# A change to a kernel

A Trainium2 kernel in raw Bass. Each change is traced through the code before it is run; then its result is given, and at the end why.

## The inputs

From the reference program:

~~~python
D_MODEL = 1024
BATCH = 1
SEQ = 512
DEPTH = 1
D_MIX = D_MODEL
RMS_EPS = 1e-6
MLSTM_HEADS = 4
MLSTM_DQK = 128
MLSTM_DV = 128
MLSTM_CHUNK = 64
MLA_HEADS = 4
MLA_Q_RANK = 256
MLA_KV_RANK = 128
MLA_NOPE = 128
MLA_ROPE = 64
MLA_DV = 128
MLA_DQK = MLA_NOPE + MLA_ROPE
ATTN_Q_BLOCK = 128
ROPE_THETA = 10000.0
PEER_HEADS = 8
PEER_N_KEYS = 128
PEER_N_EXPERTS = PEER_N_KEYS * PEER_N_KEYS
PEER_D_KEY = 256
PEER_TOPK = 16
PEER_TOKEN_BLOCK = 128
IN_SPLITS = (
    MLSTM_HEADS * MLSTM_DQK,
    MLSTM_HEADS * MLSTM_DQK,
    MLSTM_HEADS * MLSTM_DV,
    MLSTM_HEADS * MLSTM_DV,
    MLSTM_HEADS,
    MLSTM_HEADS,
    MLA_Q_RANK,
    MLA_KV_RANK,
    MLA_ROPE,
)
D_IN = sum(IN_SPLITS)
kernel_name = 'hybrid_mlstm_mla_peer_layer'
_drawn_inputs = setup_inputs
def setup_inputs(seed: int = 0) -> dict:
    key = jax.random.key(seed)
    ks = jax.random.split(key, 24)
    f32 = jnp.float32
    def normal(k, shape, scale):
        return jax.random.normal(k, shape, f32) * scale
    def gain(k, shape):
        return 1.0 + 0.02 * jax.random.normal(k, shape, f32)
    x = jax.random.normal(ks[0], (BATCH, SEQ, D_MODEL), f32)
    offsets = jax.random.randint(ks[1], (BATCH, 1), 0, 1024, dtype=jnp.int32)
    positions = (offsets + jnp.arange(SEQ, dtype=jnp.int32)[None, :]).astype(jnp.int32)
    return {
        'x': x,
        'positions': positions,
        'attn_norm_g': gain(ks[2], (DEPTH, D_MODEL)),
        'w_in': normal(ks[3], (DEPTH, D_MODEL, D_IN), D_MODEL ** -0.5),
        'b_igate': normal(ks[4], (DEPTH, MLSTM_HEADS), 0.1),
        'b_fgate': jnp.linspace(3.0, 6.0, MLSTM_HEADS, dtype=f32)[None, :] + normal(ks[5], (DEPTH, MLSTM_HEADS), 0.1),
        'mlstm_norm_g': gain(ks[6], (DEPTH, MLSTM_HEADS * MLSTM_DV)),
        'cq_norm_g': gain(ks[7], (DEPTH, MLA_Q_RANK)),
        'w_uq': normal(ks[8], (DEPTH, MLA_Q_RANK, MLA_HEADS * MLA_DQK), MLA_Q_RANK ** -0.5),
        'ckv_norm_g': gain(ks[9], (DEPTH, MLA_KV_RANK)),
        'w_ukv': normal(ks[10], (DEPTH, MLA_KV_RANK, MLA_HEADS * (MLA_NOPE + MLA_DV)), MLA_KV_RANK ** -0.5),
        'q_norm_g': gain(ks[11], (DEPTH, MLA_DQK)),
        'k_norm_g': gain(ks[12], (DEPTH, MLA_DQK)),
        'w_out': normal(ks[13], (DEPTH, D_MIX, D_MODEL), D_MIX ** -0.5),
        'ffn_norm_g': gain(ks[14], (DEPTH, D_MODEL)),
        'peer_w_q': normal(ks[15], (DEPTH, D_MODEL, PEER_HEADS * PEER_D_KEY), D_MODEL ** -0.5),
        'peer_keys_1': normal(ks[16], (DEPTH, PEER_N_KEYS, PEER_D_KEY // 2), (PEER_D_KEY // 2) ** -0.5),
        'peer_keys_2': normal(ks[17], (DEPTH, PEER_N_KEYS, PEER_D_KEY // 2), (PEER_D_KEY // 2) ** -0.5),
        'peer_u': normal(ks[18], (DEPTH, PEER_N_EXPERTS, D_MODEL), D_MODEL ** -0.5),
        'peer_v': normal(ks[19], (DEPTH, PEER_N_EXPERTS, D_MODEL), PEER_HEADS ** -0.5),
    }
def setup_inputs(seed=0):
    import zlib
    import numpy as np
    out = dict(_drawn_inputs(seed))
    spreads = {}
    factors = {'b_igate': 64.0,
     'mlstm_norm_g': 26.317,
     'cq_norm_g': 6.922,
     'ckv_norm_g': 5.536,
     'q_norm_g': 6.882,
     'k_norm_g': 6.886,
     'ffn_norm_g': 8.0}
    for name, (base, spread) in spreads.items():
        noise = np.random.default_rng([zlib.crc32(name.encode()), seed]).standard_normal(out[name].shape)
        drawn = base * np.exp(spread * noise) if base else spread * noise
        out[name] = jnp.asarray(drawn.astype(out[name].dtype))
    for name, factor in factors.items():
        out[name] = (out[name] * factor).astype(out[name].dtype)
    return out
~~~

## The kernel

This version passes the check below. Parts that the changes do not touch are left out, as marked.

~~~python
import itertools
from contextlib import ExitStack
import concourse.bass as bass
import numpy as np
from concourse import mybir
F32 = mybir.dt.float32
F32R = mybir.dt.float32r
I32 = mybir.dt.int32
U32 = mybir.dt.uint32
ALU = mybir.AluOpType
ACT = mybir.ActivationFunctionType
AX_X = mybir.AxisListType.X
P = 128
D = 1024
S = 512
TB = S // P
KD = D // P
H = 4
DH = 128
ROPE = 64
HALF = ROPE // 2
DQK = DH + ROPE
QR, KVR = 256, 128
D_IN = 4 * H * DH + 2 * H + QR + KVR + ROPE
COL_G = 4 * H * DH
NW = D_IN - COL_G
N_Q = 2 * H
N_KV = N_Q + QR
N_KR = N_KV + KVR
UNIT = 2 * DH
UNITS = COL_G // UNIT
EPS = 1e-6
PH = 8
NK = 128
TOPK = 16
NEG = -1e30
LOWEST = -3.0e38
TWO_PI = 2.0 * np.pi
MAGIC = 1.5 * 2.0**23
RUNS = []
# ... lines 41 to 49 left out
CAND = _pos
C_ID, C_IOTA, C_MIN, C_NEG, C_FREQ, C_GQ, C_GK = 0, 128, 256, 384, 512, 544, 736
C_OFF = 928
C_W = 960
PACK = float(2**15)
V_ATT, V_ML, V_CQ, V_CKV, V_BI, V_BF = 0, 8, 12, 14, 15, 16
V_W = 17
E_BLOCKS = NK
GROUP = 4
PAIR = 2 * GROUP
V_RING = 8
GROUPS = E_BLOCKS // GROUP
KEPT = 3
SAVED = E_BLOCKS - KEPT * GROUP
ND = S - P
NE = 32
NA = ND - NE
T1 = P + NE
SLOTS = PH * TOPK
CHUNK = 32
CHUNKS = NA // CHUNK
BATCH = 4
BATCHES = NA // BATCH
PRE_BODY, PRE_TRIPS = 4, 18
MAIN_BODY, MAIN_TRIPS = 8, 6
OH_RING = 4
RING = 4
MAIN_BATCHES = 16
PER_BLOCK = 3 * KD
PER_BATCH = MAIN_BODY * PER_BLOCK // MAIN_BATCHES
BATCHES_IN = [(2 * j, 2 * j + 1) for j in range(MAIN_BODY)]
PRE = PRE_BODY * PRE_TRIPS
POST = PRE + MAIN_BODY * MAIN_TRIPS
POOL_FIRST, SHARE_FROM = 16, 20
Z_BANKS = 2
POST_ADDS = 1
LEAD = 3
assert E_BLOCKS - POST == 2 * RING and PRE_BODY == RING and MAIN_BODY % RING == 0
assert MAIN_BATCHES * MAIN_TRIPS >= BATCHES > MAIN_BATCHES * (MAIN_TRIPS - 1) and MAIN_BATCHES * BATCH == 2 * CHUNK
EXP_TRIP, TRI_TRIP = PRE_TRIPS - 3, PRE_TRIPS - 2
NORM_AT, TAB_AT = 62, 68
SHARED = list(range(SHARE_FROM, POST, 2))
DOTS = [""] * POST + ["aa"] * 4 + [""] * 4
for _n in range(POST):
    if _n + 2 in SHARED:
        DOTS[_n] = "aa"
for _n in [*range(PRE - 25, PRE, 2), *range(PRE + 1, PRE + 32, 2), PRE + 4, PRE + 14, PRE + 24]:
    DOTS[_n] += "b"
for _n in [*range(PRE - 14, PRE, 4), *range(PRE + 32, POST)]:
    DOTS[_n] += "a"
U_DOTS = SLOTS + NE
GATHERS = 2 * U_DOTS
for _n in range(POST + 4, E_BLOCKS):
    DOTS[_n] = "w" * POST_ADDS
ALL_DOTS = "".join(DOTS)
# ... lines 105 to 107 left out
ORDER = [(kind, ALL_DOTS[:x].count(kind)) for x, kind in enumerate(ALL_DOTS)]
def dots_before(n):
    return len("".join(DOTS[:n]))
DOTS_PRE = dots_before(PRE)
GELU_TRIP = 4
ADDS_LEFT = GATHERS - dots_before(E_BLOCKS)
ADD_GROUPS = GROUPS - 2
def adds_of(g):
    return g * ADDS_LEFT // ADD_GROUPS - (g - 1) * ADDS_LEFT // ADD_GROUPS if g <= ADD_GROUPS else 0
assert "b" not in "".join(DOTS[PRE + GELU_TRIP * MAIN_BODY:])
PIECE_SIZE = 1800
CHOOSE_SIZES = (400, 2400, 1000, 3100, 1000, 1900, 600, 3350, 3350, 3350, 3350, 200, 400, 700)
Y_BANKS = (4, 5, 6, 7, 2, 3, 0, 1)
LAG_T, LAG_V = 3, 5
def attention_units():
    return [(h, t) for h in range(H) for t in (0, 1, 2, 3)]
# ... lines 124 to 162 left out
JOBS = front_jobs()
INDEX = {name: n for n, (name, _) in enumerate(JOBS)}
ENGINE_OF = dict(JOBS)
NTH = {name: sum(e == eng for _, e in JOBS[: n + 1]) for n, (name, eng) in enumerate(JOBS)}
D_OFF = [0, 512, 896, 1152]
D_ALL = 1280
MID = 11
WO_AT = 5
LAST_OF_UNIT = [(n, h) for n in ("mq", "mk") for h in (1, 3)] + [(n, i, TB - 1) for n in ("mv", "mo") for i in (0, 1)]
def build(nc, a):
    ctx = ExitStack()
    with ctx:
        base = 16512
        def at(name, kb, shape, dt=F32):
            return nc.alloc_sbuf_tensor_at(name, shape, dt, offset=base + int(kb * 1024))
        def sem(name):
            return ctx.enter_context(nc.semaphore(name))
        fence = ctx.enter_context(nc.sbuf_tensor("whole_sbuf", [P, (212800 // 4)], F32))
        ps = ctx.enter_context(nc.psum_tensor("banks", [P, 8, 512], F32))
# ... lines 182 to 288 left out
        ROW_KB = {kb: at(f"rows_{kb}", kb, [P, D]) for kb in (110, 114, 195, 199, 38, 42, 46, 50, 162, 118, 122, 126, 130, 34, 177)}
        WIDE, MAIN, POST_KB, LATE = (110, 114, 195, 199, 38, 42, 46, 50), (110, 114, 195, 199), (162, 110, 114), (118, 122, 126, 130, 34, 177)
        U_WIDE = DOTS_PRE // len(WIDE) * len(WIDE)
        POST_TURNS = 3
        U_LATE = U_DOTS + POST_TURNS * len(POST_KB)
        U_SLOT = [WIDE[s % len(WIDE)] if s < U_WIDE else MAIN[s % len(MAIN)] if s < U_DOTS
                  else POST_KB[(s - U_DOTS) % len(POST_KB)] if s < U_LATE
                  else (LATE + POST_KB)[(s - U_LATE) % (len(POST_KB) + len(LATE))] for s in range(len(ORDER))]
        U_ROWS = len(WIDE)
        U_NTH = [U_SLOT[:s].count(U_SLOT[s]) for s in range(len(ORDER))]
        U_BEFORE = [max([x for x in range(s) if U_SLOT[x] == U_SLOT[s]], default=None) for s in range(len(ORDER))]
        V_KB = (62, 66, 38, 42, 46, 50, 54, 58)
# ... lines 301 to 313 left out
        act_d = nc.dram_tensor("act_scratch", [GROUPS, P, GROUP, NA], F32).ap()
        h2x_d = nc.dram_tensor("h2x_scratch", [NE, D], F32).ap()
        gate_d = nc.dram_tensor("gate_scratch", [NK // PAIR, P, CHUNKS, PAIR, CHUNK], F32).ap()
# ... lines 317 to 386 left out
        act_ready = sem("act_ready")
# ... lines 388 to 401 left out
        w_ready = sem("w_ready")
# ... lines 403 to 422 left out
        def bank(job):
            return ps[:, INDEX[job] % 8, :]
        def arrived(eng, job):
            eng.wait_ge(bank_done, INDEX[job] + 1)
        def emptied(eng, job):
            eng.wait_ge(freed[ENGINE_OF[job]], NTH[job])
        def free(ins, job):
            ins.then_inc(freed[ENGINE_OF[job]], 1)
        def gate_bank(b):
            return ps[:, 4 + b % 4, :].rearrange("p (w n) -> p w n", w=BATCH)
        def lo_slot(n):
            return n % 4 if n < POST else n % 2
        def wait_ulo(eng, i, base, body):
            if isinstance(i, int):
# ... lines 437 to 449 left out
        def staged_at(b):
            chunk, t0 = divmod(b * BATCH, CHUNK)
            return stage[chunk][:, :, t0:t0 + BATCH]
        block = ctx.enter_context(nc.Block())
        @block.sync
        def _(sp):
            w_v = a["w_in"].rearrange("(k p) n -> p k n", p=P)
            def load_unit(r):
                if r >= 3:
                    sp.wait_ge(wilo_ready, r - 2)
                sp.dma_start(wi_raw[:, r % 3, :, :], w_v[:, :, r * UNIT:(r + 1) * UNIT]).then_inc(wi_in[r % 3], 16)
# ... lines 461 to 494 left out
            def load_u(n, j):
                sp.dma_start(u_raw[:, j % 4, :, :],
                             a["uT"][bass.ds(n, 1)].rearrange("o p k e -> (o p) k e")).then_inc(u_in[j % 4], 16)
# ... lines 498 to 502 left out
            def save_act(n, j, g):
                sp.wait_ge(act_ready, n + 1)
                sp.dma_start(act_d[bass.ds(g, 1), :, j % GROUP, :].rearrange("o p t -> (o p) t"),
                             act_out[:, j % RING, :]).then_inc(act_saved[j % RING], 16)
            def pre(i):
                for j in range(PRE_BODY):
                    n = i * PRE_BODY + j
                    wait_ulo(sp, i, j, PRE_BODY)
                    load_u(n + 4, j)
                    if not (isinstance(n, int) and n < 2):
                        save_act(n - 2, j + 2, i * (PRE_BODY // GROUP) + (j - 2) // GROUP)
# ... lines 514 to 522 left out
            def save_gates(i, chunk):
                sp.wait_ge(gate_staged, i * MAIN_BATCHES + (chunk + 1) * CHUNK // BATCH)
                sp.dma_start(gate_d[:, :, bass.ds(i * 2 + chunk, 1)].rearrange("g p o n t -> p g (o n t)"),
                             stage[chunk][:].rearrange("p (g n) t -> p g (n t)", n=PAIR)).then_inc(gate_saved[chunk], 16)
            def main(i, last=False):
                for j in range(MAIN_BODY):
                    n = i * MAIN_BODY + (PRE + j)
                    wait_ulo(sp, i, PRE + j, MAIN_BODY)
                    load_u(n + 4, j)
                    if not isinstance(n, int) or n - 2 < SAVED:
                        save_act(n - 2, j + 2, i * (MAIN_BODY // GROUP) + (PRE + j - 2) // GROUP)
                    if j == MAIN_BODY // 2 + 1 and not last:
                        save_gates(i, 0)
                    if j == 1 and not (isinstance(i, int) and i == 0):
                        save_gates(i - 1, 1)
# ... lines 538 to 544 left out
            def load_v(pair, m):
                sp.dma_start(v_pairs[m][:].rearrange("p n d -> p (n d)"),
                             a["v_pairs"][bass.ds(pair, 1)].rearrange("o p n d -> (o p) (n d)")).then_inc(v_in[m], 16)
            def load_act(g, q):
                sp.dma_start(act_in[q][:], act_d[bass.ds(g, 1)].rearrange("o p n t -> (o p) n t")
                             ).then_inc(actg_in[q], 16)
            def load_pair(pair, m):
                sp.dma_start(gate_pairs[m][:].rearrange("p c n t -> p (c n t)"),
                             gate_d[bass.ds(pair, 1)].rearrange("o p c n t -> (o p) (c n t)")
                             ).then_inc(pairs_in[m], 16)
            def half_pair(pair, half):
                return gate_d[pair, :, :, half * GROUP:(half + 1) * GROUP, :].rearrange("p c n t -> p c (n t)")
            def post_load_u(n):
                wait_ulo(sp, 0, n, 1)
                load_u(n + 4, n % 4)
            post_load_u(POST)
            save_gates(MAIN_TRIPS - 1, 0)
            post_load_u(POST + 1)
            sp.wait_ge(z_done, POST)
            load_v(SAVED // 2, 0)
            post_load_u(POST + 2)
            post_load_u(POST + 3)
            for q in range(RING):
                sp.wait_ge(act_saved[q], 16 * SAVED // RING)
# ... lines 569 to 612 left out
        def _(pool):
            def split_unit(r):
                pool.wait_ge(wihi_ready, r + 1)
                if r == 0:
                    pool.wait_ge(wihi_half, 1)
                nc.gpsimd.tensor_tensor(wi_lo[:, r % 2, :, :], wi_raw[:, r % 3, :, :],
                                        wi_hi[:, r % 2, :, :].bitcast(F32), ALU.subtract).then_inc(wilo_ready, 1)
            nc.gpsimd.memset(ones_sq[:], 1.0).then_inc(rr_ready, 1)
            def scale_heads(rows, last):
                emptied(pool, ("rr",))
                emptied(pool, last)
                nc.gpsimd.tensor_tensor(rows[:], rows[:], r_row[:].unsqueeze(1).to_broadcast([P, H, S]), ALU.mult
                                        ).then_inc(mqk_scaled, 1)
# ... lines 626 to 634 left out
            def over_width(ap):
                u = ap.rearrange("p (t h) -> p t h", h=H).unsqueeze(3)
                return u.to_broadcast([P, TB, H, DH])
# ... lines 638 to 647 left out
            def split_out(k):
                pool.wait_ge(wohi_ready, k + 1)
                nc.gpsimd.tensor_tensor(wo_lo[:, k, :], w_out[:, k, :], wo_hi[k].bitcast(F32),
                                        ALU.subtract).then_inc(wolo_ready, 1)
# ... lines 652 to 660 left out
            for h in range(PH):
                pool.wait_ge(wqhi_ready, h + 1)
                nc.gpsimd.tensor_tensor(wq_lo[h % 2][:], wq_raw[h % 3][:], wq_hi[h % 2][:].bitcast(F32),
                                        ALU.subtract).then_inc(wqlo_ready, 1)
            def split_u(n):
                pool.wait_ge(uhi_ready, n + 1)
                if n == 3:
                    arrived(pool, ("qry", PH - 1, 1))
                nc.gpsimd.tensor_tensor(u_lo[:, n % 4, :, :], u_raw[:, n % 4, :, :],
                                        u_hi[:, n % 4, :, :].bitcast(F32), ALU.subtract).then_inc(ulo_pool, 1)
# ... lines 671 to 689 left out
            for n in range(POOL_FIRST):
                split_u(n)
            pool.wait_ge(idx_ready, 1)
            s = 0
            for n in range(len(DOTS)):
# ... lines 695 to 697 left out
                if n + 2 in SHARED:
                    pool.wait_ge(share_open, SHARED.index(n + 2) + 1)
                    split_u(n + 2)
            while s < len(ORDER):
                gather_u(s)
                s += 1
        @block.scalar
        def _(act):
            roots = [0]
            def root(cols):
                roots[0] += 1
                act.wait_ge(var_ready, roots[0])
                nc.scalar.activation(cols, cols, ACT.Sqrt).then_inc(root_ready, 1)
            def copy(out, src):
                return nc.scalar.activation(out, src, ACT.Copy)
            def round_unit(r):
                act.wait_ge(wi_in[r % 3], r // 3 * 16 + 16)
                if r >= 2:
                    arrived(act, LAST_OF_UNIT[r - 2])
                copy(wi_hi[:, r % 2, :, :], wi_raw[:, r % 3, :, :]).then_inc(wihi_ready, 1)
# ... lines 718 to 768 left out
            def take_v(i, t):
                j = ("mv", i, t)
                arrived(act, j)
                free(nc.scalar.activation(v_aug[:, t, 2 * i:2 * i + 2, 0:DH],
                                          bank(j)[:, 0:UNIT].rearrange("p (h d) -> p h d", h=2), ACT.Copy,
                                          scale=stat[:, 2, t:t + 1]), j)
# ... lines 775 to 844 left out
                    nc.scalar.activation(mix_hi[:, k, :], bank(j), ACT.Copy).then_inc(mixhi_ready, 1)
            def take_h2(t):
                for i in range(2):
                    j = ("h2T", t, i)
                    arrived(act, j)
                    nc.scalar.activation(h2_hi[:, 4 * i:4 * i + 4, t * P:(t + 1) * P],
                                         bank(j).rearrange("p (k t) -> p k t", k=4), ACT.Copy
                                         ).then_inc(h2hi_ready, 1)
            def round_q(h):
                act.wait_ge(wq_in[h % 3], h // 3 * 16 + 16)
                if h >= 2:
                    arrived(act, ("qry", h - 2, 1))
                copy(wq_hi[h % 2][:], wq_raw[h % 3][:]).then_inc(wqhi_ready, 1)
            for t in range(TB):
                if t:
                    take_h2(t - 1)
                act.wait_ge(x2_ready, 2 * t + 2)
                if t == 3:
                    act.wait_ge(h2x_saved, 16)
                nc.scalar.activation(h2_nat[:, H2_SLOT[t], :], x_res[:, t, :], ACT.Square,
                                     accum_out=stat[:, 10, t:t + 1]).then_inc(x2_sq, 1)
                act.wait_ge(x2_sq, t + 1)
                root(stat[:, 11, t:t + 1])
                if t == 1:
                    act.wait_ge(mixed_ready, 1)
                    round_q(0)
            take_h2(TB - 1)
            arrived(act, ("out", TB - 1, 1))
            round_q(1)
            def u_arrived(n, j):
                act.wait_ge(u_in[j], n // 4 * 16 + 16 if isinstance(n, int) else (n - j) * 4 + 16)
            def round_u(n, j, first=False):
                u_arrived(n, j % 4)
                if not first:
                    act.wait_ge(z_done, n - 3)
                nc.scalar.activation(u_hi[:, j % 4, :, :], u_raw[:, j % 4, :, :], ACT.Copy).then_inc(uhi_ready, 1)
            for h in range(PH):
                for s in range(2):
                    j = ("qry", h, s)
                    n = 2 * h + s
                    arrived(act, j)
                    if n >= 4:
                        arrived(act, ("s12", (n - 3) // 2, 1))
                    free(copy(qryT[:, n % 3, :], bank(j)), j)
                if h + 2 < PH:
                    round_q(h + 2)
                if h == PH - 2:
                    round_u(0, 0, True)
            for n in range(1, LEAD):
                round_u(n, n, True)
            for j in (2, 3):
                emptied(act, JOBS[(len(JOBS) - 1) // 8 * 8 + j][0])
            nc.scalar.activation(h2_first, h2_nat[:, 0, :], ACT.Copy).then_inc(h2_placed, 1)
            def gelu(n, j, first=False):
                act.wait_ge(z_done, n + 1)
                if isinstance(n, int) and n >= SAVED:
                    nc.scalar.activation(act_kept[:, n - SAVED, :], ps[:, j % Z_BANKS, 0:NA], ACT.Gelu
                                         ).then_inc(act_ready, 1)
                    return
                if not first:
                    act.wait_ge(act_saved[j % RING], (n - j % RING) * (16 // RING))
                nc.scalar.activation(act_out[:, j % RING, :], ps[:, j % Z_BANKS, 0:NA], ACT.Gelu).then_inc(act_ready, 1)
            def trip(i, exp_after=None):
                for j in range(PRE_BODY):
                    n = i * PRE_BODY + j
                    round_u(n + LEAD, j + LEAD, isinstance(n, int) and n + LEAD < RING)
                    gelu(n, j, isinstance(i, int) and i == 0)
                    if j == exp_after:
                        act.wait_ge(gate_pre, TB)
                        nc.scalar.activation(sc_v[:], sc_v[:], ACT.Exp).then_inc(gate_exp, 1)
            trip(0)
            with act.Fori(1, EXP_TRIP) as i:
                trip(i)
            trip(EXP_TRIP, exp_after=1)
            with act.Fori(EXP_TRIP + 1, PRE_TRIPS) as i:
                trip(i)
            round_u(PRE + LEAD, LEAD)
            act.wait_ge(dot_done, U_WIDE)
            def take_gates(i, b, first):
                act.wait_ge(gate_done, i * MAIN_BATCHES + (b + 1))
                if b * BATCH % CHUNK == 0 and not first:
                    act.wait_ge(gate_saved[b * BATCH // CHUNK], i * 16)
                nc.scalar.activation(staged_at(b), gate_bank(b).rearrange("p w n -> p n w"), ACT.Copy).then_inc(gate_staged, 1)
            def token(i, b, w):
                return i * (MAIN_BATCHES * BATCH) + (b * BATCH + w + NE)
            def one_hot(i, b):
                slot, m = b % OH_RING, i * (MAIN_BATCHES // 2) + (b // 2)
                for w in range(BATCH):
                    at_t = tab[:, 2, bass.ds(token(i, b, w), 1)]
                    nc.scalar.activation(oh2[:, slot, w, :], iota, ACT.Square, bias=at_t, scale=-1.0
                                         ).then_inc(oh_square, 1)
                act.wait_ge(oh_square, m * BATCH + BATCH)
                nc.scalar.activation(oh2[:, slot, :, :], oh2[:, slot, :, :], ACT.Relu, bias=1.0, scale=-1.0
                                     ).then_inc(oh_scalar, 1)
            act.wait_ge(tab_ready, 1)
            one_hot(0, 1)
            def main(i, first=False, last=False):
                for j in range(MAIN_BODY):
                    n = i * MAIN_BODY + (PRE + j)
                    if not last or i * MAIN_BATCHES + 2 * j < BATCHES:
                        take_gates(i, 2 * j, first)
                    if not last or i * MAIN_BATCHES + 2 * j + 3 < BATCHES:
                        one_hot(i, 2 * j + 3)
                    round_u(n + LEAD + 1, j + LEAD + 1)
                    gelu(n, j)
                    if not last or i * MAIN_BATCHES + 2 * j + 1 < BATCHES:
                        take_gates(i, 2 * j + 1, first)
                    if isinstance(i, int) and i == GELU_TRIP and j == 2:
                        act.wait_ge(dot_done, dots_before(PRE + GELU_TRIP * MAIN_BODY))
                        nc.scalar.activation(z1[:], z1[:], ACT.Gelu).then_inc(z1_ready, 1)
            main(0, True)
            with act.Fori(1, GELU_TRIP) as i:
                main(i)
            main(GELU_TRIP)
            main(MAIN_TRIPS - 1, last=True)
            def round_v(x, turn):
                act.wait_ge(v_in[x // 2], turn * 16 + 16)
                nc.scalar.activation(v_hi[x][:], v_raw[x], ACT.Copy).then_inc(vhi_ready, 1)
            def round_w(g, q, first=False):
                act.wait_ge(w_ready, g + 1)
                if not first:
                    act.wait_ge(v_done, (g - 1) * GROUP)
                nc.scalar.activation(w_hi[q][:], w32[:], ACT.Copy).then_inc(whi_ready, 1)
            def round_group(g, q, turn, first=False):
                round_v(q * GROUP, turn)
                round_w(g, q, first)
                for j in range(1, GROUP):
                    round_v(q * GROUP + j, turn)
            for j in range(2 * RING):
                n = POST + j
                if n + LEAD + 1 < E_BLOCKS:
                    round_u(n + LEAD + 1, j + LEAD + 1)
                gelu(n, j)
                if j in (2, 3):
                    for b in range(2 * j - 4, 2 * j - 2):
                        round_v(b, 0)
                if j == 4:
                    round_w(0, 0, True)
                if j == 2 * RING - 1:
                    act.wait_ge(dot_done, U_DOTS)
                    nc.scalar.activation(z0[:], z0[:], ACT.Gelu).then_inc(z0_ready, 1)
            act.wait_ge(z_done, E_BLOCKS)
            round_group(1, 1, 0, True)
            with act.Fori(1, GROUPS // 2) as i:
                for q in range(2):
                    round_group(i * 2 + q, q, i)
            for c in range(KD):
                act.wait_ge(y_done, c + 1)
                copy(yT[:, c, :], ps[:, Y_BANKS[c], 0:ND]).then_inc(yT_ready, 1)
        @block.vector
        def _(dve):
            steps = [0]
            def step(ins):
                steps[0] += 1
                ins.then_inc(dve_step, 1)
            def settle():
                dve.wait_ge(dve_step, steps[0])
            roots = [0]
            def variance(sums_ap, n, var):
                nc.vector.tensor_scalar(var, sums_ap, 1.0 / n, EPS, ALU.mult, ALU.add).then_inc(var_ready, 1)
            def inverse(var, out):
                roots[0] += 1
                dve.wait_ge(root_ready, roots[0])
                step(nc.vector.reciprocal(out, var))
                settle()
            def inv_root(sums_ap, n, var, out):
                variance(sums_ap, n, var)
                inverse(var, out)
            def bc(ap, axis, n):
                u = ap.unsqueeze(axis)
                shape = list(u.shape)
                shape[axis] = n
                return u.to_broadcast(shape)
            nc.vector.memset(stat[:, 15, 31:32], 1.0).then_inc(one_ready, 1)
            dve.wait_ge(wi_in[0], 16)
            nc.vector.tensor_copy(wi_hi[:, 0, KD // 2:, :], wi_raw[:, 0, KD // 2:, :]).then_inc(wihi_half, 1)
            dve.wait_ge(vecs_in, 16)
            for k in range(KD):
                dve.wait_ge(hhi_ready, k + 1)
                nc.vector.scalar_tensor_tensor(
                    out=hT_lo[:, k, :], in0=xT[:, k, :], scalar=vecs[:, V_ATT + k:V_ATT + k + 1],
                    in1=hT_hi[:, k, :].bitcast(F32), op0=ALU.mult, op1=ALU.subtract).then_inc(hlo_ready, 1)
            dve.wait_ge(c_in, 16)
            nc.vector.tensor_copy(c_hi[:], c_raw[:]).then_inc(chi_ready, 1)
            dve.wait_ge(chi_ready, 1)
            nc.vector.tensor_tensor(c_lo[:], c_raw[:], c_hi[:].bitcast(F32), ALU.subtract).then_inc(clo_ready, 1)
            dve.wait_ge(x_sq, TB)
            inv_root(stat[:, 0, 0:TB], D, stat[:, 1, 0:TB], stat[:, 2, 0:TB])
            dve.wait_ge(consts_in, 32)
            for t in range(TB):
                nc.vector.tensor_scalar(diag[:, t, :], ident, stat[:, 2, t:t + 1], None, ALU.mult).then_inc(rr_ready, 1)
            for t in range(TB):
                arrived(dve, ("c", t))
                free(nc.vector.tensor_scalar(c_nat[:, t, :], bank(("c", t))[:, 0:NW], stat[:, 2, t:t + 1], None,
                                             ALU.mult), ("c", t))
            arrived(dve, ("rr",))
            free(nc.vector.tensor_copy(r_row[:], bank(("rr",))), ("rr",))
            for j, row, v in ((("gi",), g_i, V_BI), (("gf",), g_f, V_BF)):
                arrived(dve, j)
                free(nc.vector.tensor_scalar(row[:], bank(j)[0:H, :], vecs[0:H, v:v + 1], None, ALU.add), j)
            emptied(dve, ("gf",))
            step(nc.vector.tensor_scalar(g_F[:], g_f[:], -1.0, None, ALU.mult))
            settle()
            nc.vector.tensor_tensor(g_tmp[:], g_f[:], g_F[:], ALU.max).then_inc(fabs_ready, 1)
            dve.wait_ge(c_sq, 3 * TB)
            step(nc.vector.tensor_scalar(stat[:, 0, 8:12], stat[:, 0, 8:12], float(QR) / KVR, None, ALU.mult))
            settle()
            inv_root(stat[:, 0, 4:12], QR, stat[:, 1, 4:12], stat[:, 2, 4:12])
            for c0, c1, x in ((N_Q, N_KV, 4), (N_KV, N_KR, 8)):
                v = c_nat[:, :, c0:c1]
                nc.vector.tensor_tensor(v, v, bc(stat[:, 2, x:x + 4], 2, c1 - c0), ALU.mult).then_inc(c_ready, 1)
            dve.wait_ge(ln_ready, 1)
            step(nc.vector.scalar_tensor_tensor(out=g_f[:], in0=g_f[:], scalar=0.0, in1=g_tmp[:],
                                                op0=ALU.min, op1=ALU.subtract))
            settle()
            step(nc.vector.memset(g_tmp[:], 1.0))
            settle()
            step(nc.vector.tensor_tensor_scan(out=g_F[:], data0=g_tmp[:], data1=g_f[:], initial=0.0,
                                              op0=ALU.mult, op1=ALU.add))
            settle()
            step(nc.vector.tensor_tensor(g_u[:], g_i[:], g_F[:], ALU.subtract))
            settle()
            step(nc.vector.tensor_tensor_scan(out=g_M[:], data0=g_tmp[:], data1=g_u[:], initial=0.0,
                                              op0=ALU.mult, op1=ALU.max))
            settle()
            nc.vector.tensor_tensor(g_f[:], g_F[:], g_M[:], ALU.add).then_inc(m_ready, 1)
            nc.vector.tensor_scalar(g_i[:], g_M[:], -1.0, None, ALU.mult).then_inc(m_ready, 1)
            dve.wait_ge(pos_in, 16)
            step(nc.vector.tensor_copy(pos_f[:], pos_i[:]))
            settle()
            for t in range(TB):
                step(nc.vector.tensor_scalar(ang[:, 0, t, :], freq, pos_f[:, t:t + 1], None, ALU.mult))
            settle()
            step(nc.vector.tensor_scalar(ang[:, 1, :, :], ang[:, 0, :, :], 1.0 / TWO_PI, MAGIC, ALU.mult, ALU.add))
            settle()
            step(nc.vector.tensor_scalar(ang[:, 1, :, :], ang[:, 1, :, :], MAGIC, None, ALU.subtract))
            settle()
            c1 = 6.28125
            c2 = float(np.float32(np.round((TWO_PI - c1) * 2**20) / 2**20))
            c3 = float(TWO_PI - c1 - c2)
            for c in (c1, c2, c3):
                step(nc.vector.scalar_tensor_tensor(out=ang[:, 0, :, :], in0=ang[:, 1, :, :], scalar=-c,
                                                    in1=ang[:, 0, :, :], op0=ALU.mult, op1=ALU.add))
                settle()
            pi = float(np.float32(3.1415925))
            step(nc.vector.tensor_scalar(ang[:, 0, :, :], ang[:, 0, :, :], pi, -pi, ALU.min, ALU.max))
            settle()
            step(nc.vector.tensor_scalar(ang[:, 2, :, :], ang[:, 0, :, :], -1.0, None, ALU.mult))
            settle()
            step(nc.vector.tensor_tensor(ang[:, 1, :, :], ang[:, 0, :, :], ang[:, 2, :, :], ALU.max))
            settle()
            nc.vector.tensor_scalar(ang[:, 1, :, :], ang[:, 1, :, :], -1.0, TWO_PI / 4, ALU.mult,
                                    ALU.add).then_inc(ang_ready, 1)
            for k in range(3):
                j = ("cT", k)
                arrived(dve, j)
                free(nc.vector.tensor_scalar(cT[:, k, :], bank(j), vecs[:, V_CQ + k:V_CQ + k + 1], None,
                                             ALU.mult), j)
            for h in range(H):
                arrived(dve, ("mk", h))
                free(nc.vector.tensor_copy(mkT[:, h, :], bank(("mk", h))), ("mk", h))
            for t in range(TB):
                for i in range(2):
                    j = ("kv", t, i)
                    arrived(dve, j)
                    free(nc.vector.tensor_copy(kv_nat[:, t, 2 * i:2 * i + 2, :, :],
                                               bank(j).rearrange("p (h w d) -> p h w d", h=2, w=2)), j)
# ... lines 1112 to 1230 left out
            def take_h2(t):
                for i in range(2):
                    dve.wait_ge(h2hi_ready, 2 * t + i + 1)
                    part = (slice(None), slice(4 * i, 4 * i + 4), slice(t * P, (t + 1) * P))
                    j = ("h2T", t, i)
                    nc.vector.tensor_tensor(h2_lo[part], bank(j).rearrange("p (k t) -> p k t", k=4),
                                            h2_hi[part].bitcast(F32), ALU.subtract).then_inc(h2lo_ready, 1)
                    dve.wait_ge(h2lo_ready, 2 * t + i + 1)
                    dve.sem_inc(freed["D"], 1)
# ... lines 1240 to 1282 left out
            def choose(t):
# ... lines 1284 to 1347 left out
                dve.wait_ge(tri_ready, 2 * t)
            def split_u(n):
                dve.wait_ge(uhi_ready, n + 1)
                if n >= POST + 2:
                    dve.wait_ge(z_done, n - 1)
                nc.vector.tensor_tensor(u_lo[:, lo_slot(n), :, :], u_raw[:, n % 4, :, :],
                                        u_hi[:, n % 4, :, :].bitcast(F32), ALU.subtract).then_inc(ulo_dve, 1)
            dots = [0]
            def dot():
                n = dots[0]
                dots[0] += 1
                if n == 0:
                    dve.wait_ge(h2_placed, 1)
                dve.wait_ge(ug_in[U_SLOT[n]], U_NTH[n] * 16 + 16)
                rows = ROW_KB[U_SLOT[n]]
                kind, x = ORDER[n]
                if kind == "b" and x == 0:
                    dve.wait_ge(h2x_in, 16 * (P // NE))
                if kind in "ab":
                    h2, z = (h2_first, z0) if kind == "a" else (h2x[:], z1)
                    nc.vector.tensor_tensor_reduce(rows[:], rows[:], h2, 1.0, 0.0, ALU.mult, ALU.add,
                                                   z[:, x:x + 1]).then_inc(dot_done, 1)
                    return
                if x == 0:
                    dve.wait_ge(*((z1_ready, 1) if kind == "w" else (z0_ready, 1)))
                    if kind == "w":
                        dve.wait_ge(g1_in, 16 * (P // NE))
                    z, g = (z1, g1) if kind == "w" else (z0, g0)
                    step(nc.vector.tensor_tensor(z[:], z[:], g[:], ALU.mult))
                    settle()
                dve.wait_ge(dot_done, n)
                if kind == "w" and x == 0:
                    nc.vector.tensor_scalar(acc_b[:], rows[:], z1[:, 0:1], None, ALU.mult).then_inc(dot_done, 1)
                    return
                w, into = (z1, acc_b[:]) if kind == "w" else (z0, x_res[:, 0, :])
                nc.vector.scalar_tensor_tensor(out=into, in0=rows[:], scalar=w[:, x:x + 1], in1=into,
                                               op0=ALU.mult, op1=ALU.add).then_inc(dot_done, 1)
            def normalise():
                dve.wait_ge(gate_exp, 1)
                step(nc.vector.reduce_sum(sums[:], sc_v[:], axis=AX_X))
                settle()
                step(nc.vector.reciprocal(sums[:], sums[:]))
                settle()
                nc.vector.tensor_tensor(tri[:, :, 0, :].rearrange("p t (h k) -> p t h k", h=PH), sc_v[:, 1:],
                                        bc(sums[:, 1:, :], 3, TOPK), ALU.mult).then_inc(tri_ready, 1)
                step(nc.vector.tensor_tensor(g0[:].rearrange("p (h k) -> p h k", h=PH), sc_v[:, 0],
                                             bc(sums[:, 0, :], 2, TOPK), ALU.mult))
                step(nc.vector.reduce_sum(fold[:], ident.rearrange("p (g t) -> p t g", t=NE), axis=AX_X))
            for _ in choose(0):
                pass
            def splits_and_dots(n):
                if n + 2 in SHARED:
                    nc.vector.memset(opened[:, SHARED.index(n + 2):SHARED.index(n + 2) + 1], 0.0).then_inc(share_open, 1)
                else:
                    split_u(n + 2)
                for _ in DOTS[n]:
                    dot()
            work, done = itertools.chain(*(choose(t) for t in range(1, TB))), 0
            sizes = itertools.cycle(CHOOSE_SIZES)
            for n in range(POOL_FIRST - 2, PRE):
                while done < (n - POOL_FIRST + 3) * PIECE_SIZE:
                    done += next(sizes)
                    next(work, None)
                splits_and_dots(n)
                if n == NORM_AT:
                    normalise()
                if n == TAB_AT:
                    for t in range(TB - 1):
                        dve.wait_ge(triT_done, t + 1)
                        step(nc.vector.tensor_copy(tab[:, :, t * P:(t + 1) * P],
                                                   ps[:, 4 + t, 0:3 * P].rearrange("p (w t) -> p w t", w=3)))
            assert next(work, 0) == 0
            settle()
            dve.sem_inc(tab_ready, 1)
            def one_hots(n):
                slot = n % OH_RING
                if n >= OH_RING:
                    dve.wait_ge(gate_done, n - (OH_RING - 1))
                t0 = n * BATCH + NE
                if n % 2 == 0:
                    nc.vector.tensor_tensor(oh2[:, slot, :, :], bc(iota, 1, BATCH),
                                            bc(tab[:, 2, t0:t0 + BATCH], 2, NK), ALU.is_equal).then_inc(oh_ready, 1)
                for t in range(t0, t0 + BATCH):
                    w = t - t0
                    nc.vector.tensor_scalar(gate_rows[:, slot, w, :], iota, tab[:, 1, t:t + 1], tab[:, 0, t:t + 1],
                                            ALU.is_equal, ALU.mult).then_inc(oh_ready, 1)
            one_hots(0)
            one_hots(1)
            for i in range(MAIN_TRIPS):
                for j in range(MAIN_BODY):
                    splits_and_dots(PRE + i * MAIN_BODY + j)
                    for n in range(2):
                        if i * MAIN_BATCHES + 2 * j + 2 + n < BATCHES:
                            one_hots(i * MAIN_BATCHES + 2 * j + 2 + n)
            def split_v(b):
                dve.wait_ge(vhi_ready, b + 1)
                x = b % V_RING
                nc.vector.tensor_tensor(v_lo[x][:], v_raw[x], v_hi[x][:].bitcast(F32), ALU.subtract
                                        ).then_inc(vlo_ready, 1)
            def weights(g):
                if g:
                    dve.wait_ge(wlo_ready, g)
                    m, half = divmod(g - 1, 2)
                    dve.wait_ge(pairs_in[m % 2], m // 2 * 16 + 16)
                    gate = gate_pairs[m % 2][:, :, half * GROUP:(half + 1) * GROUP, :]
                else:
                    dve.wait_ge(gates_in, 16)
                    gate = gates[:]
                if g < KEPT:
                    n0 = SAVED + g * GROUP
                    acts = act_kept[:, g * GROUP:(g + 1) * GROUP, :]
                    dve.wait_ge(act_ready, n0 + GROUP)
                else:
                    acts = act_in[g % 2][:]
                    dve.wait_ge(actg_in[g % 2], ((g - KEPT) // 2) * 16 + 16)
                nc.vector.tensor_tensor(
                    w32[:].rearrange("p n (c t) -> p n c t", t=CHUNK),
                    acts.rearrange("p n (c t) -> p n c t", t=CHUNK),
                    gate.rearrange("p c n t -> p n c t"), ALU.mult).then_inc(w_ready, 1)
            def split_w(g):
                dve.wait_ge(whi_ready, g + 1)
                nc.vector.tensor_tensor(w_lo[g % 2][:], w32[:], w_hi[g % 2][:].bitcast(F32),
                                        ALU.subtract).then_inc(wlo_ready, 1)
            def post_dots(n):
                for _ in DOTS[n]:
                    dot()
            post_dots(POST)
            split_u(POST + 2)
            post_dots(POST + 1)
            split_u(POST + 3)
            post_dots(POST + 2)
            split_u(POST + 4)
            post_dots(POST + 3)
            split_v(0)
            split_v(1)
            split_u(POST + 5)
            dve.wait_ge(dot_done, U_DOTS)
            split_v(2)
            split_v(3)
            split_u(POST + 6)
            weights(0)
            post_dots(POST + 4)
            split_w(0)
            post_dots(POST + 5)
            split_u(POST + 7)
            weights(1)
            post_dots(POST + 6)
            post_dots(POST + 7)
            for g in range(1, GROUPS):
                adds = [(x + 1) * adds_of(g) // 5 - x * adds_of(g) // 5 for x in range(5)]
                def add(x):
                    for _ in range(adds[x]):
                        dot()
                split_v(g * GROUP)
                add(0)
                split_w(g)
                add(1)
                split_v(g * GROUP + 1)
                add(2)
                split_v(g * GROUP + 2)
                if g + 1 < GROUPS:
                    weights(g + 1)
                add(3)
                split_v(g * GROUP + 3)
                add(4)
            for o in range(6):
                half, t = o // 3, 1 + o % 3
                dve.wait_ge(yT_turned, o + 1)
                v = x_res[:, t, half * 512:(half + 1) * 512]
                nc.vector.tensor_tensor(v, v, ps[:, Y_BANKS[o], :], ALU.add).then_inc(y_added, 1)
        @block.tensor
        def _(pe):
            mm = nc.tensor.matmul
            def start(job):
                n = INDEX[job]
                if n >= 8:
                    emptied(pe, JOBS[n - 8][0])
                return bank(job)
            def done(ins):
                ins.then_inc(bank_done, 1)
            def three_passes(o, lhs, rhs, passes=(0, 1, 2), before=(), each=None):
                for n in passes:
                    x, y = ((0, 0), (0, 1), (1, 0))[n]
                    for at_n, ready, count in before:
                        if at_n == n:
                            pe.wait_ge(ready, count)
                    for k in range(KD):
                        if each is not None and n == 0:
                            pe.wait_ge(each, k + 1)
                        last = mm(o, lhs(x, k), rhs(y, k), start=n == k == 0, stop=n == 2 and k == KD - 1)
                return last
            h_parts = (hT_hi, hT_lo)
            def narrow(t, passes):
                return three_passes(bank(("c", t))[:, 0:NW], lambda x, k: h_parts[x][:, k, t * P:(t + 1) * P],
                                    lambda x, k: (c_hi, c_lo)[x][:, k, :], passes)
            def projected(name, h, passes=(0, 1, 2), before=()):
                r = (0 if name == "mq" else 2) + h // 2
                c0 = h % 2 * DH
                return three_passes(bank((name, h)), lambda x, k: (wi_hi, wi_lo)[x][:, r % 2, k, c0:c0 + DH],
                                    lambda x, k: h_parts[x][:, k, :], passes, before)
            pe.wait_ge(wihi_ready, 1)
            pe.wait_ge(wihi_half, 1)
            for h in range(2):
                start(("mq", h))
            first = ((hhi_ready, 0, wi_hi), (hhi_ready, 0, wi_lo), (hlo_ready, 1, wi_hi))
            for n, (ready, x, wi) in enumerate(first):
                if n == 1:
                    pe.wait_ge(wilo_ready, 1)
                for k in range(KD):
                    if n != 1:
                        pe.wait_ge(ready, k + 1)
                    for h in range(2):
                        last = mm(bank(("mq", h)), wi[:, 0, k, h * DH:(h + 1) * DH], h_parts[x][:, k, :],
                                  start=n == k == 0, stop=n == 2 and k == KD - 1)
                        if n == 2 and k == KD - 1:
                            done(last)
            pe.wait_ge(chi_ready, 1)
            for t in range(TB):
                start(("c", t))
                narrow(t, (0,))
            pe.wait_ge(clo_ready, 1)
            for t in range(TB):
                done(narrow(t, (1, 2)))
            o = start(("rr",))
            pe.wait_ge(rr_ready, 1 + TB)
            for t in range(TB):
                last = mm(o[:, t * P:(t + 1) * P], ones_sq[:], diag[:, t, :], start=True, stop=True)
            done(last)
            for w, j in enumerate((("gi",), ("gf",))):
                o = start(j)
                emptied(pe, ("c", TB - 1))
                for t in range(TB):
                    last = nc.tensor.transpose(o[0:H, t * P:(t + 1) * P], c_nat[:, t, w * H:(w + 1) * H], ident)
                done(last)
            for w, name in enumerate(("mq", "mk")):
                if w:
                    pe.wait_ge(c_ready, 2)
                    for k in range(3):
                        o = start(("cT", k))
                        for t in range(TB):
                            last = nc.tensor.transpose(o[:, t * P:(t + 1) * P],
                                                       c_nat[:, t, N_Q + k * P:N_Q + (k + 1) * P], ident)
                        done(last)
                for h in range(0 if w else 2, H):
                    pe.wait_ge(wilo_ready, 2 * w + h // 2 + 1)
                    start((name, h))
                    done(projected(name, h))
            pe.wait_ge(wsmall_in, 32)
            emptied(pe, ("cT", 2))
            for t in range(TB):
                for i in range(2):
                    o = start(("q", t, i))
                    for k in range(2):
                        last = mm(o[:, 0:2 * DQK], cT[:, k, t * P:(t + 1) * P],
                                  w_uq[:, k, i * 2 * DQK:(i + 1) * 2 * DQK], start=k == 0, stop=k == 1)
                    done(last)
            for t in range(TB):
                for i in range(2):
                    o = start(("kv", t, i))
                    done(mm(o, cT[:, 2, t * P:(t + 1) * P], w_ukv[:, i * 512:(i + 1) * 512], start=True, stop=True))
            for w, name in enumerate(("mv", "mo")):
                if w:
                    pe.wait_ge(m_ready, 2)
                    pe.wait_ge(em_ready, 1)
                    o = start(("rowT",))
                    for x, row in enumerate((g_u, g_f)):
                        for t in range(TB):
                            last = nc.tensor.transpose(o[:, (x * TB + t) * H:(x * TB + t + 1) * H],
                                                       row[:, t * P:(t + 1) * P], ident[0:H, 0:H])
                    done(last)
                for i in range(2):
                    r = 4 + 2 * w + i
                    pe.wait_ge(wilo_ready, r + 1)
                    for t in range(TB):
                        o = start((name, i, t))
# ... lines 1623 to 1688 left out
            def transpose_h2(t):
                pe.wait_ge(h2_ready, t + 1)
                for i in range(2):
                    o = start(("h2T", t, i))
                    for k in range(4):
                        c0 = (4 * i + k) * P
                        last = nc.tensor.transpose(o[:, k * P:(k + 1) * P], h2_nat[:, H2_SLOT[t], c0:c0 + P], ident)
                    done(last)
# ... lines 1697 to 1706 left out
            def queries(h, s, t0=0, t1=TB):
                pe.wait_ge(wqlo_ready, h + 1)
                o = bank(("qry", h, s))[:, t0 * P:t1 * P]
                pe.wait_ge(h2hi_ready, 2 * t1)
                return three_passes(o, lambda x, k: (wq_hi, wq_lo)[x][h % 2][:, k, s * P:(s + 1) * P],
                                    lambda x, k: (h2_hi, h2_lo)[x][:, k, t0 * P:t1 * P],
                                    before=[(1, h2lo_ready, 2 * t1)])
# ... lines 1714 to 1769 left out
            def gate_matrices(i, b, first=False):
                n = i * MAIN_BATCHES + b
                pe.wait_ge(oh_ready, i * (MAIN_BATCHES // 2 * 9) + (b // 2 * 9 + (9 if b % 2 else 5)))
                if b % 2:
                    pe.wait_ge(oh_scalar, i * (MAIN_BATCHES // 2) + (b // 2 + 1))
                if not first:
                    pe.wait_ge(gate_staged, n - 3)
                slot = b % OH_RING
                for w in range(BATCH):
                    last = mm(gate_bank(b)[:, w, :], oh2[:, slot, w, :], gate_rows[:, slot, w, :], start=True, stop=True)
                last.then_inc(gate_done, 1)
            def main(i, first=False, last=False):
                for j in range(MAIN_BODY):
                    between = [((b + 1) * PER_BATCH - 1 - j * PER_BLOCK,
                                lambda b=b: gate_matrices(i, b, first and b < 4))
                               for b in BATCHES_IN[j] if not last or i * MAIN_BATCHES + b < BATCHES]
                    first_product(i * MAIN_BODY + (PRE + j), j, i, PRE + j, MAIN_BODY, between=between)
# ... lines 1787 to 1789 left out
            main(MAIN_TRIPS - 1, last=True)
            for n in range(POST, E_BLOCKS):
                first_product(n, n, 0, n, 1, lo_ring=2)
            def turn(half, chunks):
                for c in chunks:
                    pe.wait_ge(yT_ready, max(c + 1, 3 * half + 3))
                    for t in range(3):
                        o = ps[:, Y_BANKS[3 * half + t], c % 4 * P:(c % 4 + 1) * P]
                        end = nc.tensor.transpose(o, yT[:, c, t * P:(t + 1) * P], ident)
                        if c % 4 == 3:
                            end.then_inc(yT_turned, 1)
            def product(b, x, g, q, c, start=False, stop=False):
                ds = slice(c * P, (c + 1) * P)
                y = ps[:, Y_BANKS[c], NE:ND]
                j = x % GROUP
                mm(y, v_hi[x][:, ds], w_hi[q][:, j, :], start=start, stop=False)
                mm(y, v_hi[x][:, ds], w_lo[q][:, j, :], start=False, stop=False)
                return mm(y, v_lo[x][:, ds], w_hi[q][:, j, :], start=False, stop=stop)
            def second(g, q, first=False):
                pe.wait_ge(wlo_ready, g + 1)
                for j in range(GROUP):
                    b, x = g * GROUP + j, q * GROUP + j
                    pe.wait_ge(vlo_ready, b + 1)
                    for c in range(KD):
                        if first and j == 0 and c == 4:
                            pe.wait_ge(dot_done, U_DOTS)
                        if first and j == 0 and c == 6:
                            pe.wait_ge(act_ready, E_BLOCKS)
                        end = product(b, x, g, q, c, start=first and j == 0)
                    end.then_inc(v_done, 1)
            def second_last(g, q):
                pe.wait_ge(wlo_ready, g + 1)
                pe.wait_ge(vlo_ready, (g + 1) * GROUP)
                for c in range(KD):
                    if c == 6:
                        turn(0, range(4))
                    if c == 7:
                        turn(1, (4, 5))
                    for j in range(GROUP):
                        end = product(g * GROUP + j, q * GROUP + j, g, q, c, stop=j == GROUP - 1)
                    end.then_inc(y_done, 1)
                turn(1, (6, 7))
# ... lines 1832 to 1842 left out
def kernel(x, positions, attn_norm_g, w_in, b_igate, b_fgate, mlstm_norm_g, cq_norm_g, w_uq, ckv_norm_g,
# ... lines 1844 to 1848 left out
    def col(v):
        return np.asarray(v).reshape(-1, P).T
    def rows(v):
        return np.broadcast_to(np.asarray(v).reshape(1, -1), (P, np.asarray(v).size))
# ... lines 1853 to 1892 left out
    aps = {k: nc.dram_tensor("in_" + k, v.shape, mybir.dt.from_np(v.dtype), kind="ExternalInput").ap()
           for k, v in arrays.items()}
    aps["out"] = nc.dram_tensor("y", (S, D), mybir.dt.float32, kind="ExternalOutput").ap()
# ... lines 1896 to 1899 left out
~~~

## The check

Each version is built for the chip and then run in the instruction-level simulator with its race detector on. The run must end, and the outputs must be finite and agree with the reference within bounds. A version can fail by a data race, a semaphore race, a deadlock, NaN or inf, wrong values, a read of memory that it has not written, or a refusal by the build. The simulator fills memory that was never written with NaN and refuses most reads of bytes that still belong to an earlier tile.

## Change 1, to the kernel above

~~~diff
--- before.py
+++ after.py
@@ -972,13 +972,13 @@
                     round_v(q * GROUP + j, turn)
             for j in range(2 * RING):
                 n = POST + j
+                gelu(n, j)
                 if n + LEAD + 1 < E_BLOCKS:
                     round_u(n + LEAD + 1, j + LEAD + 1)
-                gelu(n, j)
-                if j in (2, 3):
-                    for b in range(2 * j - 4, 2 * j - 2):
+                if j in (4, 6):
+                    for b in range(j - 4, j - 2):
                         round_v(b, 0)
-                if j == 4:
+                if j == 5:
                     round_w(0, 0, True)
                 if j == 2 * RING - 1:
                     act.wait_ge(dot_done, U_DOTS)
@@ -1478,18 +1478,18 @@
             post_dots(POST + 2)
             split_u(POST + 4)
             post_dots(POST + 3)
+            split_u(POST + 5)
+            split_u(POST + 6)
             split_v(0)
             split_v(1)
-            split_u(POST + 5)
             dve.wait_ge(dot_done, U_DOTS)
+            weights(0)
+            split_u(POST + 7)
+            split_w(0)
+            post_dots(POST + 4)
             split_v(2)
             split_v(3)
-            split_u(POST + 6)
-            weights(0)
-            post_dots(POST + 4)
-            split_w(0)
             post_dots(POST + 5)
-            split_u(POST + 7)
             weights(1)
             post_dots(POST + 6)
             post_dots(POST + 7)
~~~

### Trace

1. Hunk 1 (scalar, POST loop): `gelu(n, j)` moves ahead of `round_u`. `round_v(0..1)` moves from j=2 to j=4, `round_v(2..3)` from j=3 to j=6, and `round_w(0, 0, True)` from j=4 to j=5. It touches `ps` banks 0/1, `act_kept`, `u_hi`, `v_hi`, `w_hi[0]`, `act_ready`, `uhi_ready`, `vhi_ready` and `whi_ready`.
Hunk 2 (vector): `split_u(125)` and `split_u(126)` go before `split_v(0)`. `weights(0)`, `split_u(127)` and `split_w(0)` go before `post_dots(124)`, and `split_v(2)`/`split_v(3)` come after it. It touches `u_lo`, `v_lo`, `w32`, `w_lo[0]`, `ulo_dve`, `vlo_ready`, `w_ready` and `wlo_ready`.

2. Constants: PRE=72, POST=120, E_BLOCKS=128, SAVED=116, U_DOTS=160.
The new range gives `range(0, 2)` at j=4 and `range(2, 4)` at j=6. Blocks 0,1,2,3 are each rounded once and in order, so `vhi_ready` reaching b+1 still names block b. On the vector side, u splits run 122, 123, 124, 125, 126, 127 and v splits 0, 1, 2, 3, each once. The counts keep their meaning.

3. Does swapping `gelu` and `round_u` break anything?
At j=0, `gelu(120)` waits `z_done` 121, and `round_u(124, ...)` waits `z_done, n - 3` = 121. The threshold is the same. At j=3 both wait 124. `u_hi` slot 124%4=0 was read by the split and product of block 120, and `z_done` 121 follows both. From j=4 on there is no `round_u`. `gelu` at j=7 reads bank 1 after `z_done` 128. PSUM order is unchanged.

4. Is `u_lo` overwritten too early?
`lo_slot` gives n%2 here. `split_u(125)` waits `z_done` 124, so product 123 has finished with slot 1. `split_u(126)` waits 125 for slot 0, last used by 124. `split_u(127)` waits 126 for slot 1, last used by 125. Each split carries its own wait, so its new place leaves it ordered. The `uhi_ready` values 126, 127 and 128 come from j=1, 2 and 3 on the scalar queue, ahead of any v or w work there.

5. Deadlock trial.
The vector queue reaches `split_u(126)` and needs `z_done` 125. Product 124 needs `split_u(124)`, already issued, and an emptied bank from `gelu(122)`. That holds.
`split_v(0)` needs `vhi_ready` 1 from j=4, behind `gelu(124)` (`z_done` 125). That holds, subject to `v_in[0]`, loaded by the printed `load_v(SAVED // 2, 0)`.
`weights(0)` needs `act_ready` 120, `gates_in`, and dots to 160; the last are issued by `post_dots(123)`.
`split_u(127)` needs product 125, whose split is earlier.
Scalar j=5 does `gelu(125)` (`z_done` 126) and then `round_w` on `w_ready` 1. `weights(0)` is ahead of everything on the vector queue that needs `whi_ready`.
`split_w(0)` takes `whi_ready` 1 from there. Scalar j=6 needs `z_done` 127; `split_u(126)` is done, and the bank of product 126 was emptied by `gelu(124)`. `vhi_ready` 3 and 4 then release `split_v(2)` and `split_v(3)`.
Product 127 needs `split_u(127)` and `gelu(125)`, which precedes `round_w`. No cycle appears.

6. Scalar j=7 waits `dot_done` 160, already required before `weights(0)`. `post_dots(124)` is the first w dot and needs `z1_ready`, given in the main loop at trip 4. It does not feed `split_w(0)`, so running later costs only time. The gathers' own waits are in left-out `gather_u`.

7. Were implicit orders lost for memory reuse?
Formerly `w32` was first written after `split_u(126)` (`z_done` 125) and `vhi_ready` 4. Now it follows `split_u(126)` and `vhi_ready` 2, whose round sits behind `gelu(124)`: still 125, and the `dot_done` 160 wait is kept. `w_hi[0]` formerly followed `z_done` 125 and now 126. `w_lo[0]` follows it and is later too. `v_hi[0]` and `v_lo[0]` follow 125 where 123 sufficed. Every write into a possibly reused area has at least as high a product bound. What drops out before `weights(0)` is arrival and rounding of v 2 and 3, which it does not read. Buffer addresses and the SP loads of `gates` and pair 1 are left out and not guessed at.

8. `w32` reuse: `weights(1)` has `dve.wait_ge(wlo_ready, g)` = 1, so `split_w(0)` has read it, and that split waited for `whi_ready` 1. Its `act_ready` 124 is met at j=3. `second(0)` waits `wlo_ready` 1 and `vlo_ready` b+1 per block, so late v splits only delay it. Its banks 2 and 3 keep the `act_ready` E_BLOCKS guard where printed at c=6 and the dot guard at c=4.

9. Weighing: every moved operation carries its own semaphore wait and no cross-queue cycle forms. The riskiest new access is `split_u(127)` placed before `split_w(0)`, closed by `dve.wait_ge(z_done, n - 1)` together with `gelu(125)` standing ahead of `round_w`. The remaining doubt is a left-out SP or pool wait tied to the old order. The forecast is a pass.

Verdict before the run: it passes the check (chance of passing: 88 in 100).

### Result

The version passed the check.

## Why change 1 passed

A near version failed with a data race:

~~~text
RaceCondition: Single-core race (core 0)
WRITE(w32_198) without proper synchronization with prior op WRITE(rows_195_159) which is DVE instruction #1683, but this WRITE is only synchronized with DVE instructions through #1682.
Prior Instruction I-6378 : DVE TENSOR_TENSOR_REDUCE wait:S[rows_in_195]>=512 out=[dt.float32@rows_195_159_set:[[1024, 128], [1, 1024]], dt.float32@z0_154_set+126:[[128, 128], [1, 1]]] in=[dt.float32@rows_195_159_set:[[1024, 128], [1, 1024]], dt.float32@banks_set+1024:[[4096, 128], [1, 1024]], 0, 1] isa_opcode=174 verify=True op_name=TENSOR_TENSOR_REDUCE rd1_en=True subdim=0 shape=CustomDveShape.TTSS imm2=0.0 row=1 perf_max=0 stateful=False 
[cut]
~~~

From that version to this one:

~~~diff
--- before.py
+++ after.py
@@ -1483,9 +1483,9 @@
             split_v(0)
             split_v(1)
+            dve.wait_ge(dot_done, U_DOTS)
             weights(0)
             split_u(POST + 7)
             split_w(0)
             post_dots(POST + 4)
-            dve.wait_ge(dot_done, U_DOTS)
             split_v(2)
             split_v(3)
~~~

The easiest place to break is the first write of `w32` in `weights(0)`. By the near version's message, `w32` shares bytes with the gather rows `rows_195`, and a dot writes those too: `tensor_tensor_reduce(rows[:], rows[:], ...)`. The change moves `weights(0)` ahead of `split_v(2)` and `split_v(3)` but leaves `dve.wait_ge(dot_done, U_DOTS)` directly above it. Each dot increments `dot_done`, so 160 means that every a and b dot has completed.

The near version put that wait after `post_dots(POST + 4)`. The message pairs WRITE(w32) with I-6378, whose output `z0_154_set+126` makes it a-dot 126. That is dot 158, and `MAIN[158 % 4]` is 195. The checker saw synchronisation only through DVE instruction #1682, one short of #1683. The deciding rule comes from the message: program order on DVE alone does not order two writes for the checker. The Trainium skill's VectorE page likewise says that DRAIN does not make a same-engine read-after-write safe, but it measured no write-after-write with several operations between.

The remaining moves keep their own waits: `z_done` in `split_u`, `vhi_ready` in `split_v`, and `whi_ready` in `split_w`.

On a chip. No chip run of this version is shown, and a pass in the simulator leaves that open.

The trace in hindsight. The forecast was right. Step 7 decided it with "the `dot_done` 160 wait is kept", though it did not know which bytes that wait protects. Addresses were left out, and step 9 named `split_u(127)` as riskiest instead of the `w32` write.

Step 8 is false in "Its banks 2 and 3 keep the `act_ready` E_BLOCKS guard". With `Y_BANKS = (4, 5, 6, 7, 2, 3, 0, 1)`, c=6 and c=7 are banks 0 and 1, which that guard covers. Banks 2 and 3 are c=4 and c=5, behind the `dot_done` guard.

Step 5 leaned on the left-out `first_product` for the emptied bank. The result settles, for the simulator, step 9's doubt about SP or pool waits and step 7's about addresses.

To carry over. When a first write to a buffer is moved on the same Vector queue, check that the completion wait for the last user of its bytes still stands above it; here `dve.wait_ge(dot_done, U_DOTS)` must precede `weights(0)`.
